# A change to a kernel

A Trainium2 kernel in Tile for eight cores. Each change is traced through the code before it is run; then its result is given, and at the end why.

## The inputs

From the reference program:

~~~python
D_MODEL = 1024
BATCH = 1
SEQ = 256
DEPTH = 1
CHUNK = 64
EPS = 1e-6
MLA_HEADS = D_MODEL // 128
MLA_NOPE = 64
MLA_ROPE = 32
MLA_V = 64
Q_LORA = D_MODEL // 4
KV_LORA = D_MODEL // 8
ROPE_THETA = 10000.0
Q_BLOCK = 128
CA_HEADS = D_MODEL // 128
CA_DIM = 64
CA_LEFT = 8
CA_BAND = (CA_LEFT + 1) * CHUNK
REL_MAX = 256
REL_SIZE = CHUNK + REL_MAX
MIX_WIDTH = MLA_HEADS * MLA_V + CA_HEADS * CA_DIM
IN_WIDTH = Q_LORA + KV_LORA + MLA_ROPE + 3 * CA_HEADS * CA_DIM
N_EXPERTS = 32
TOP_K = 4
D_EXPERT = D_MODEL
SWIGLU_LIMIT = 7.0
SWIGLU_ALPHA = 1.702
ROW_BLOCK = 256
kernel_name = 'hybrid_mla_chunkattn_moe'
_drawn_inputs = setup_float32
def setup_float32(seed: int = 0) -> dict:
    key = jax.random.key(0)
    ks = jax.random.split(key, 24)
    L, D, E, F = DEPTH, D_MODEL, N_EXPERTS, D_EXPERT
    nrm = lambda k, shape, s: jax.random.normal(k, shape, jnp.float32) * s
    gain = lambda k, shape: 1.0 + 0.02 * jax.random.normal(k, shape, jnp.float32)
    return {
        'x': nrm(ks[0], (BATCH, SEQ, D), 1.0),
        'c': nrm(ks[1], (BATCH, D), 1.0),
        'w_ada': nrm(ks[2], (L, D, 6 * D), D ** -0.5),
        'b_ada': nrm(ks[3], (L, 6 * D), 0.02),
        'g_pre_mix': gain(ks[4], (L, D)),
        'g_post_mix': gain(ks[5], (L, D)),
        'g_pre_ffn': gain(ks[6], (L, D)),
        'g_post_ffn': gain(ks[7], (L, D)),
        'w_in': nrm(ks[8], (L, D, IN_WIDTH), D ** -0.5),
        'g_q': gain(ks[9], (L, Q_LORA)),
        'w_qb': nrm(ks[10], (L, Q_LORA, MLA_HEADS * (MLA_NOPE + MLA_ROPE)), Q_LORA ** -0.5),
        'g_kv': gain(ks[11], (L, KV_LORA)),
        'w_kvb': nrm(ks[12], (L, KV_LORA, MLA_HEADS * (MLA_NOPE + MLA_V)), KV_LORA ** -0.5),
        'rel_bias': nrm(ks[13], (L, CA_HEADS, REL_SIZE), 0.5),
        'w_o': nrm(ks[14], (L, MIX_WIDTH, D), MIX_WIDTH ** -0.5),
        'w_router': nrm(ks[15], (L, D, E), D ** -0.5),
        'b_router': nrm(ks[16], (L, E), 0.01),
        'w_gu': nrm(ks[17], (L, E, D, 2 * F), D ** -0.5),
        'b_gu': nrm(ks[18], (L, E, 2 * F), 0.02),
        'w_down': nrm(ks[19], (L, E, F, D), F ** -0.5),
        'b_down': nrm(ks[20], (L, E, D), 0.02),
    }
def setup_float32(seed=0):
    import zlib
    import numpy as np
    out = dict(_drawn_inputs(seed))
    spreads = {}
    factors = {'g_post_ffn': 6.283, 'g_q': 3.543, 'b_gu': 6.095, 'b_down': 8.0}
    for name, (base, spread) in spreads.items():
        noise = np.random.default_rng([zlib.crc32(name.encode()), seed]).standard_normal(out[name].shape)
        drawn = base * np.exp(spread * noise) if base else spread * noise
        out[name] = __import__('jax').numpy.asarray(drawn.astype(out[name].dtype))
    for name, factor in factors.items():
        out[name] = (out[name] * factor).astype(out[name].dtype)
    return out
def setup_inputs():
    return {k: jnp.asarray(v).astype(jnp.bfloat16) for k, v in setup_float32(0).items()}
~~~

## The kernel

This version passes the check below. Parts that the changes do not touch are left out, as marked.

~~~python
import numpy as np
from concourse import bass, mybir
F32 = mybir.dt.float32
F16 = mybir.dt.float16
BF = mybir.dt.bfloat16
ALU = mybir.AluOpType
ACTF = mybir.ActivationFunctionType
AX = mybir.AxisListType
ET = mybir.EngineType
EPS = 1e-6
NS = 128
DEPTH = 3
WA, WB = 10, 3
def input_shard_spec():
    C = ("core_a", "core_b", "hbm")
    return {
        "w_ada": (None, None, C),
        "b_ada": (None, C),
        "rel_bias": (None, C, None),
        "w_qb": (None, None, C),
        "w_kvb": (None, None, C),
        "w_o": (None, None, C),
# ... lines 23 to 27 left out
def _tables():
    half = 16
    inv = 10000.0 ** (-np.arange(half, dtype=np.float64) / half)
    ang = np.arange(256, dtype=np.float64)[None, :] * inv[:, None]
    cos = np.concatenate([np.cos(ang)] * 2, 0)
    sin = np.concatenate([np.sin(ang)] * 2, 0)
    return np.concatenate([cos, sin], 0).astype(np.float32)
def kernel(tc, ins, outs):
    nc = tc.nc
    out = outs[0]
    G = [list(range(8))]
    V, S, T, P, SY = nc.vector, nc.scalar, nc.tensor, nc.gpsimd, nc.sync
# ... lines 40 to 42 left out
    with es:
        cst = es.enter_context(tc.sbuf_pool(name="cst", bufs=1))
        wk = es.enter_context(tc.sbuf_pool(name="wk", bufs=1))
        wp = es.enter_context(tc.sbuf_pool(name="wp", bufs=1))
# ... lines 47 to 50 left out
        def ct(shape, dt, name):
            return cst.tile(shape, dt, name=name)
        cur = [pL]
        OUT = {"modT", "rko", "go", "goT", "x1all", "g2", "A2f", "r2", "hx", "bgT", "bdn", "eq", "ohx", "pg"}
        INL = {"hT", "xT", "gT", "e1", "oT", "ssx", "bada", "brb", "gpo"}
        INA = {"cT", "wada", "gall", "xnT"}
        def wt(shape, dt, name):
            p = wk if name in OUT else pL if name in INL else pA if name in INA else cur[0]
            return p.tile(shape, dt, name=name)
        identf = ct([128, 128], F32, "identf")
        P.memset(identf[:], 0.0)
        P.affine_select(out=identf[:], in_=identf[:], compare_op=ALU.not_equal, fill=1.0, base=0,
                        pattern=[[-1, 128]], channel_multiplier=1)
        identb = ct([128, 128], BF, "identb")
        V.tensor_copy(identb[:], identf[:])
        identh = ct([128, 128], F16, "identh")
        V.tensor_copy(identh[:], identf[:])
        onesf = ct([128, 128], F32, "onesf")
        V.memset(onesf[:], 1.0)
        mhalf = ct([128, 2], F32, "mhalf")
        V.memset(mhalf[:], -0.5)
        onesb = ct([128, 128], BF, "onesb")
        V.memset(onesb[:], 1.0)
        onesh = ct([128, 128], F16, "onesh")
        V.memset(onesh[:], 1.0)
        tri = ct([128, 128], F16, "tri")
        P.affine_select(out=tri[:], in_=onesh[:], compare_op=ALU.is_gt, fill=0.0, base=0,
                        pattern=[[1, 128]], channel_multiplier=-1)
        iota16 = ct([128, 256], F16, "iota16")
        wv = ct([1, 3], F32, "wv")
        P.iota(iota16[:], pattern=[[1, 256]], base=0, channel_multiplier=0, allow_small_or_imprecise_dtypes=True)
        V.tensor_copy(wv[:], iota16[0:1, 1:4])
        selm = ct([48, 8, 16], F32, "selm")
        P.affine_select(out=selm[:], in_=onesf[0:48, :].rearrange("p (c t) -> p c t", t=16),
                        compare_op=ALU.is_equal, fill=0.0, base=-40, pattern=[[-1, 8], [0, 16]],
                        channel_multiplier=1)
        blk = ct([128, 8, 16], F32, "blk")
        t16 = ct([128, 8, 16], F32, "t16")
        P.affine_select(out=t16[:], in_=onesf[:].rearrange("p (c t) -> p c t", t=16), compare_op=ALU.is_equal,
                        fill=0.0, base=0, pattern=[[-16, 8], [-1, 16]], channel_multiplier=1)
        V.tensor_reduce(out=blk[:, 0, :], in_=t16[:].rearrange("p c t -> p t c"), axis=AX.X, op=ALU.add)
        for c in range(1, 8):
            V.tensor_copy(blk[:, c, :], blk[:, 0, :])
        skr = ct([64, 64], F16, "skr")
        P.affine_select(out=skr[:], in_=onesh[0:64, 0:64], compare_op=ALU.is_equal, fill=0.0, base=0,
                        pattern=[[0, 2], [-1, 32]], channel_multiplier=1)
        skr2 = ct([64, 64], F16, "skr2")
        P.affine_select(out=skr2[:], in_=onesh[0:64, 0:64], compare_op=ALU.is_equal, fill=0.0, base=-32,
                        pattern=[[0, 2], [-1, 32]], channel_multiplier=1)
        V.tensor_add(skr[:], skr[:], skr2[:])
        flip = ct([128, 128], BF, "flip")
        flip2 = ct([128, 128], BF, "flip2")
        for f, b in ((flip, -63), (flip2, -191)):
            P.affine_select(out=f[:], in_=onesb[:], compare_op=ALU.is_equal, fill=0.0, base=b,
                            pattern=[[1, 128]], channel_multiplier=1)
        V.tensor_add(flip[:], flip[:], flip2[:])
        mskT = ct([128, 128], BF, "mskT")
        V.memset(mskT[:], 0.0)
        V.memset(mskT[64:128, 0:64], -1e30)
        def warm(t, lhsT, rhs, n):
            for _ in range(n):
                T.matmul(t, lhsT=lhsT, rhs=rhs, start=True, stop=True)
        def after(inst, first):
            tc.add_manual_dep(
                inst.ins, first.ins.name,
                mybir.DependencyInfo(mybir.DependencyClass.NoSync, mybir.DependencyReason.DATA),
                reason="order")
        def rows(ap, n):
            return ap.rearrange("(k p) -> k p", p=128)
        stream = []
        def chain(i, depth):
            if len(stream) >= depth:
                tc.add_manual_dep(
                    i.ins,
                    stream[-depth].ins.name,
                    mybir.DependencyInfo(mybir.DependencyClass.Sync, mybir.DependencyReason.DATA),
                    reason="load depth",
                )
            stream.append(i)
        def ld(out, in_):
            chain(SY.dma_start(out=out, in_=in_), 5)
# ... lines 132 to 159 left out
        BT = wt([128, 256], BF, "BT")
# ... lines 161 to 176 left out
        for r0, n, nm in ((0, 8, "g_pre_mix"), (8, 8, "g_pre_ffn"), (16, 8, "g_post_mix"), (24, 2, "g_q"), (26, 1, "g_kv")):
            P.dma_start(out=gall[r0 : r0 + n, :], in_=rows(ins[nm][0, :], n))
        wgu_t, wdn_t, parts = {}, {}, []
        for e in range(4):
            gu_src = ins["w_gu"][0, e].rearrange("(k p) (g f) -> p k g f", p=128, g=2)
            dn_src = ins["w_down"][0, e].rearrange("(k p) d -> p k d", p=128)
            for j in range(4):
                for g in range(2):
                    parts.append(("gu", e, j, g, gu_src[:, :, g, j * 256 : (j + 1) * 256]))
                parts.append(("dn", e, j, 0, dn_src[:, 2 * j : 2 * j + 2, :]))
        def wtile(shape, kind, e, j):
            if 11 <= e * 4 + j < 13:
                return cur[0].tile(shape, BF, name=f"{kind}{e}{j}")
            return wp.tile(shape, BF, tag=kind, bufs=11, name=f"{kind}{e}{j}")
        def weights(n, after=None):
            for _ in range(n):
                if not parts:
                    return
                kind, e, j, g, src = parts.pop(0)
                if kind == "gu":
                    if g == 0:
                        wgu_t[e, j] = wtile([128, 8, 2, 256], "gu", e, j)
                    i = SY.dma_start(out=wgu_t[e, j][:, :, g, :], in_=src)
                else:
                    wdn_t[e, j] = wtile([128, 2, 1024], "dn", e, j)
                    i = SY.dma_start(out=wdn_t[e, j][:], in_=src)
                if after is not None:
                    tc.add_manual_dep(
                        i.ins,
                        after.ins.name,
                        mybir.DependencyInfo(mybir.DependencyClass.Sync, mybir.DependencyReason.DATA),
                        reason="exchange first",
                    )
                chain(i, DEPTH)
        weights(WA)
        V.memset(tab[0:64, :], 1.0)
        wkr = wt([128, 8, 64], BF, "wkr")
# ... lines 214 to 228 left out
        with tc.psum_pool(name="ps0", bufs=1) as ps:
# ... lines 230 to 236 left out
            for t in range(2):
                pxt = ps.tile([128, 8, 128], BF, name="pxt", tag="pxt", bufs=2)
# ... lines 239 to 243 left out
                prb = ps.tile([128, 128], F32, name="prb", tag="prb", bufs=2)
# ... lines 245 to 258 left out
            pm = ps.tile([128, 6, 2], F32, name="pm")
# ... lines 260 to 265 left out
            pmr = ps.tile([6, 128], F32, name="pmr")
# ... lines 267 to 282 left out
            wm = ps.tile([128, 256], F32, name="wm")
            warm(wm[:], xT[:, 0, 0:128], xT[:, 1, :], 16)
            pgl = ps.tile([128, 28], BF, name="pgl", tag="pgl")
            T.transpose(pgl[:, 0:27], gall[:], identb[0:27, 0:27])
            V.tensor_copy(gT[:], pgl[:, 0:27])
            pmt = ps.tile([128, 48], F32, name="pmt", tag="pmr")
# ... lines 289 to 299 left out
            af = pL.tile([128, 8], F32, name="af")
            V.tensor_tensor(af[:], modT[:, 16:24], gT[:, 16:24], ALU.mult)
            pbg = ps.tile([128, 64], BF, name="pbg", tag="pgl")
# ... lines 303 to 310 left out
        with tc.psum_pool(name="ps1", bufs=1, reuse_waits="tile") as ps:
            zkv = ps.tile([128, 2, 128], F32, name="zkv")
            zc = ps.tile([128, 2, 256], F32, name="zc")
# ... lines 314 to 333 left out
            zk = ps.tile([64, 256], F32, name="zk")
            for k in range(8):
                T.matmul(zk[:], lhsT=wkr[:, k, :], rhs=hT[:, k, :], start=(k == 0), stop=(k == 7))
            pq = ps.tile([128, 256], F32, name="pq", tag="pa", bufs=2)
# ... lines 338 to 343 left out
            pst = ps.tile([128, 2], F32, name="pst", tag="pst")
# ... lines 345 to 352 left out
            zqk = ps.tile([128, 256], F32, name="zqk")
# ... lines 354 to 357 left out
            pkt = ps.tile([128, 256], F16, name="pkt", tag="pa", bufs=2)
# ... lines 359 to 362 left out
            pk = ps.tile([128, 256], F32, name="pk", tag="pa", bufs=2)
# ... lines 364 to 370 left out
            zv = ps.tile([128, 2, 64], F32, name="zv")
# ... lines 372 to 375 left out
            pv = ps.tile([128, 2, 64], F32, name="pv", tag="pst")
# ... lines 377 to 382 left out
            aA = pL.tile([128, 8], F32, name="aA")
            P.tensor_tensor(aA[:], A2f[:], af[:], ALU.mult)
            dga = pL.tile([128, 128], F32, name="dga")
            P.tensor_scalar(dga[:], identf[:], af[:, bass.ds(pid, 1)], None, ALU.mult)
            wru = pL.tile([128, 32], F32, name="wru")
            P.tensor_scalar(wru[:], wr[:, bass.ds(pid, 1), :].rearrange("p o e -> p (o e)"),
                            aA[:, bass.ds(pid, 1)], None, ALU.mult)
            wr2 = pL.tile([128, 8, 32], F32, name="wr2")
            P.tensor_tensor(wr2[:], wr[:], A2f[:].unsqueeze(2).to_broadcast([128, 8, 32]), ALU.mult)
            wrh = pL.tile([128, 8, 64], F16, name="wrh")
            P.tensor_copy(wrh[:, :, 0:32], wr2[:])
            P.tensor_tensor(wrh[:, :, 32:64], wr2[:], wrh[:, :, 0:32], ALU.subtract)
            shh = pL.tile([128, 2, 8], F16, name="shh")
            P.tensor_copy(shh[:, 0, :], modT[:, 24:32])
            P.tensor_tensor(shh[:, 1, :], modT[:, 24:32], shh[:, 0, :], ALU.subtract)
        with tc.psum_pool(name="ps2", bufs=1, reuse_waits="tile") as ps:
            pT = wt([128, 2, 2, 256], F16, "pT")
            po = ps.tile([128, 256], F32, name="po", tag="po")
            nm = wt([128, 2, 2], F32, "nm")
            sm = wt([128, 2, 2], F32, "sm")
            for t in range(2):
                w = 128 * (t + 1)
                ts_ = slice(t * 128, t * 128 + 128)
                for hd in (1, 0):
                    sp = ps.tile([128, 256], F32, name="sp", tag="sp", bufs=2)
# ... lines 408 to 425 left out
                    pp = ps.tile([128, 2, 128], F16, name="pp", tag="pp", bufs=2)
# ... lines 427 to 430 left out
                    for kc in range(t + 1):
                        T.matmul(po[pr, ts_], lhsT=v[:, hd, kc, :], rhs=pT[:, hd, kc, ts_],
                                 start=(kc == 0), stop=(kc == t))
                (S.copy if t == 0 else V.tensor_copy)(oT[:, ts_], po[:, ts_])
            wm2 = ps.tile([128, 256], F32, name="wm2", tag="sp", bufs=2)
            warm(wm2[:], oT[:, 0:128], oT[:], 12)
# ... lines 437 to 439 left out
            oall = wt([128, 8, 256], F16, "oall")
            with tc.collective(replica_groups=G, shared_outs=[oall[:]], sems=1) as cc:
                inc = cc.remote_dma_broadcast_einops(oall[:], oT[:], remote_sem=cc.sems[0], repeat="R p f -> S p R f")
                cc.wait_inc(cc.sems[0], inc, acquire=[oall[:]])
            pab = ps.tile([128, 128], F32, name="pab", tag="vec", bufs=2)
            T.matmul(pab[:], lhsT=onesf[:], rhs=dga[:], start=True, stop=True)
            abc = wt([128, 128], F32, "abc")
            V.tensor_copy(abc[:], pab[:])
            pw = ps.tile([128, 2, 64], F32, name="pw", tag="vec", bufs=2)
# ... lines 449 to 452 left out
            W = wt([128, 2, 32], F32, "W")
            V.tensor_copy(W[:], pw[:, :, 0:32])
            V.tensor_tensor(W[:], pw[:, :, 32:64], W[:], ALU.add)
            pc = ps.tile([128, 32], F32, name="pc", tag="vec", bufs=2)
# ... lines 457 to 462 left out
            pg2 = ps.tile([128, 128], F32, name="pg2", tag="vec", bufs=2)
            T.matmul(pg2[:], lhsT=selm[:].rearrange("p c t -> p (c t)"), rhs=e1[:], start=True, stop=True)
            g2 = wt([128, 128], F32, "g2")
            V.tensor_tensor(g2[:], pg2[:], gpo[:], ALU.mult)
# ... lines 467 to 470 left out
            po2 = ps.tile([128, 2, 128], F32, name="po2")
            for t in range(2):
                for r in range(8):
                    mm = T.matmul(po2[:, t, :], lhsT=oall[:, r, t * 128 : (t + 1) * 128], rhs=wo[:, r, :],
                                  start=(r == 0), stop=(r == 7))
                    if t == 0 and r == 0:
                        weights(WB, after=mm)
            pot = ps.tile([128, 256], F32, name="pot", tag="po")
            for r in range(8):
                T.matmul(pot[:], lhsT=wo[:, r, :], rhs=oall[:, r, :], start=(r == 0), stop=(r == 7))
            V.tensor_tensor(aoh[:], po2[:], abc[:].unsqueeze(1).to_broadcast([128, 2, 128]), ALU.mult)
            for t in range(2):
                S.activation(out=j2[:, t, :], in_=po2[:, t, :], func=ACTF.Square, accum_out=st[:, t, 32:33])
                V.scalar_tensor_tensor(j3[:, t, :], aoh[:, t, :], 2.0, xs[:, t, :], ALU.mult, ALU.mult,
                                       accum_out=st[:, t, 33:34])
            potf = wt([128, 256], F32, "potf")
            S.copy(potf[:], pot[:])
            for t in range(2):
                S.activation(out=j2[:, t, :], in_=aoh[:, t, :], func=ACTF.Square, accum_out=st[:, t, 34:35])
            pu = ps.tile([128, 2, 32], F32, name="pu", tag="vec", bufs=2)
            for t in range(2):
                T.matmul(pu[:, t, :], lhsT=potf[:, t * 128 : (t + 1) * 128], rhs=wru[:], start=True, stop=True)
            V.tensor_copy(st[:, :, 0:32], pu[:])
            wm3 = ps.tile([128, 256], F32, name="wm3", tag="sp", bufs=2)
            warm(wm3[:], aoh[:, 0, :], aoh[:].rearrange("p t d -> p (t d)"), 14)
            stall = wt([128, 8, 70], F32, "stall")
            aoall = wt([128, 2, 1024], F16, "aoall")
            with tc.collective(replica_groups=G, shared_outs=[stall[:], aoall[:]], sems=2) as cc:
                i0 = cc.remote_dma_broadcast_einops(stall[:], st[:].rearrange("p t s -> p (t s)"),
                                                    remote_sem=cc.sems[0], repeat="R p f -> S p R f")
# ... lines 501 to 506 left out
            red = V.tensor_reduce(out=sg[:], in_=sv[:, :, 32:35, :], axis=AX.X, op=ALU.add)
            weights(33 - WA - WB, after=red)
            U = wt([128, 2, 32], F32, "U")
            for t in range(2):
# ... lines 511 to 513 left out
            P.tensor_tensor(r1[:], r1[:], mhalf[:, 0:2], ALU.pow)
            hx = wt([128, 2, 1024], F16, "hx")
            hx0 = V.scalar_tensor_tensor(hx[:, 0, :], aoall[:, 0, :], r1[:, 0:1], x[:, 0, :], ALU.mult, ALU.add)
            m2 = wt([128, 2], F32, "m2")
            P.tensor_tensor(m2[:], sg[:, :, 2], r1[:], ALU.mult)
            P.tensor_tensor(m2[:], m2[:], sg[:, :, 1], ALU.add)
            P.tensor_tensor(m2[:], m2[:], r1[:], ALU.mult)
            P.tensor_tensor(m2[:], m2[:], ssx[:], ALU.add)
            r2 = wt([128, 2], F32, "r2")
            P.tensor_scalar(r2[:], m2[:], 1.0 / 1024, EPS, ALU.mult, ALU.add)
            P.tensor_tensor(r2[:], r2[:], mhalf[:, 0:2], ALU.pow)
            hq = wt([128, 512], F16, "hq")
            P.tensor_scalar(hq[:], aoall[:, 1, 512:1024], r1[:, 1:2], None, ALU.mult)
            P.tensor_tensor(hx[:, 1, 512:1024], hq[:], x[:, 1, 512:1024], ALU.add)
            Lg = wt([128, 2, 32], F32, "Lg")
            for t in range(2):
                V.scalar_tensor_tensor(W[:, t, :], U[:, t, :], r1[:, t : t + 1], W[:, t, :], ALU.mult, ALU.add)
            for t in range(2):
                lgi = V.scalar_tensor_tensor(Lg[:, t, :], W[:, t, :], r2[:, t : t + 1], Cb[:], ALU.mult, ALU.add)
                if t == 0:
                    after(lgi, hx0)
# ... lines 535 to 540 left out
            for t in range(2):
                V.max(m8[:, t, :], Lg[:, t, :])
                V.tensor_scalar(mskh[:, t, :], Lg[:, t, :], m8[:, t, 3:4], None, ALU.is_ge)
            V.tensor_copy(msk[:], mskh[:])
            V.tensor_scalar(nmx[:], m8[:, :, 0], -1.0, None, ALU.mult)
            wm4 = ps.tile([128, 256], F32, name="wm4", tag="sp", bufs=2)
            warm(wm4[:], onesh[:], hx[:, 0, 0:256], 10)
            prk = ps.tile([128, 3, 32], F32, name="prk", tag="vec", bufs=2)
            T.matmul(prk[:, 0, :], lhsT=tri[:], rhs=mskh[:, 0, :], start=True, stop=True)
            T.matmul(prk[:, 1, :], lhsT=onesh[:], rhs=mskh[:, 0, :], start=True, stop=False)
            T.matmul(prk[:, 1, :], lhsT=tri[:], rhs=mskh[:, 1, :], start=False, stop=True)
            T.matmul(prk[:, 2, :], lhsT=onesh[:], rhs=mskh[:, 0, :], start=True, stop=False)
            T.matmul(prk[:, 2, :], lhsT=onesh[:], rhs=mskh[:, 1, :], start=False, stop=True)
            for t in range(2):
                S.activation(out=ex[:, t, :], in_=Lg[:, t, :], func=ACTF.Exp, bias=nmx[:, t : t + 1])
            V.scalar_tensor_tensor(hx[:, 1, 0:512], aoall[:, 1, 0:512], r1[:, 1:2], x[:, 1, 0:512], ALU.mult, ALU.add)
            rk = wt([128, 2, 32], F32, "rk")
            V.scalar_tensor_tensor(rk[:], prk[:, 0:2, :], 1.0, msk[:], ALU.add, ALU.mult)
            rko = wt([128, 2, 4], F32, "rko")
            V.tensor_scalar(rko[:], rk[:, :, bass.ds(pid * 4, 4)], -1.0, None, ALU.add)
            eq = wt([128, 2, 4, 128], F16, "eq")
            ohx = wt([128, 2, 640], F16, "ohx")
            pg = wt([128, 2, 512], F16, "pg")
            for t in range(2):
                for e in range(4):
                    V.tensor_scalar(eq[:, t, e, :], iota16[:, 0:128], rko[:, t, e : e + 1], None, ALU.is_equal)
                S.activation(out=ohx[:, t, 0:192].rearrange("p (e s) -> p e s", e=3), in_=eq[:, t, 0:3, 0:64],
                             func=ACTF.Copy, scale=r2[:, t : t + 1])
                S.activation(out=ohx[:, t, 192:320], in_=eq[:, t, 3, :], func=ACTF.Copy, scale=r2[:, t : t + 1])
            flg = ct([1, 2], mybir.dt.int32, "flg")
            cnt = ct([1, 4], F32, "cnt")
            fj = ct([1, 3], F32, "fj")
            fg = ct([1, 8], F32, "fg")
            one3 = onesf[0:1, 0:3]
            V.tensor_copy(cnt[:], prk[0:1, 2, bass.ds(pid * 4, 4)])
            c3 = cnt[:, 0:3]
            V.scalar_tensor_tensor(fj[:], c3, 64.0, wv[:], ALU.is_gt, ALU.mult, accum_out=fg[:, 0:1])
            V.scalar_tensor_tensor(fj[:], c3, 64.0, one3, ALU.is_gt, ALU.mult, accum_out=fg[:, 1:2])
            V.scalar_tensor_tensor(fj[:], c3, 128.0, one3, ALU.is_gt, ALU.mult, accum_out=fg[:, 2:3])
            V.scalar_tensor_tensor(fj[:], c3, 192.0, one3, ALU.is_gt, ALU.mult, accum_out=fg[:, 3:4])
            V.scalar_tensor_tensor(fg[:, 0:1], fg[:, 2:3], 3.0, fg[:, 0:1], ALU.mult, ALU.add)
            V.scalar_tensor_tensor(fg[:, 0:1], fg[:, 1:2], 1.0, fg[:, 0:1], ALU.is_le, ALU.mult)
            V.tensor_scalar(fg[:, 4:5], fg[:, 2:3], 1.0, 7.0, ALU.min, ALU.add)
            V.scalar_tensor_tensor(fg[:, 4:5], fg[:, 1:2], 1.0, fg[:, 4:5], ALU.is_gt, ALU.mult)
            V.tensor_tensor(fg[:, 0:1], fg[:, 0:1], fg[:, 4:5], ALU.max)
            V.tensor_scalar(fg[:, 3:4], fg[:, 3:4], 0.0, 8.0, ALU.is_gt, ALU.mult)
            V.tensor_tensor(flg[:, 0:1], fg[:, 0:1], fg[:, 3:4], ALU.max)
            V.tensor_scalar(flg[:, 1:2], cnt[:, 3:4], 128.0, None, ALU.is_gt)
            for t in range(2):
                V.scalar_tensor_tensor(ex[:, t, :], ex[:, t, :], 1.0, msk[:, t, :], ALU.mult, ALU.mult,
                                       accum_out=gs[:, t : t + 1])
            V.reciprocal(gs[:], gs[:])
            go = wt([128, 2, 4], F32, "go")
            for t in range(2):
                V.tensor_scalar(go[:, t, :], ex[:, t, bass.ds(pid * 4, 4)], gs[:, t : t + 1], None, ALU.mult)
            goh = wt([128, 2, 4], F16, "goh")
            V.tensor_copy(goh[:], go[:])
            pgt = ps.tile([4, 256], F16, name="pgt", tag="pp", bufs=2)
# ... lines 599 to 605 left out
            x1all = wt([128, 2, 128], F16, "x1all")
            with tc.collective(replica_groups=G, shared_outs=[x1all[:]], sems=1) as cc:
                i2 = cc.remote_dma_broadcast_einops(x1all[:], x1h[:], remote_sem=cc.sems[0],
                                                    rearrange="R (S t) h d -> S (R t) h d")
                cc.wait_inc(cc.sems[0], i2, acquire=[x1all[:]])
        esC.close()
        esL.close()
        wk2 = es.enter_context(tc.sbuf_pool(name="pD", bufs=1, reuse_waits="tile"))
        cur[0] = wk2
        weights(len(parts))
        CE = (ET.PE, ET.Activation, ET.DVE)
        xe = wk2.tile([128, 8, 640], F16, name="xe")
        xev = xe[:].rearrange("p k (a c) -> p k a c", a=2)
        def scale_x(dst, src, kk, act):
            if act:
                S.activation(out=dst, in_=src, func=ACTF.Identity, scale=A2f[:, kk : kk + 1],
                             bias=modT[:, 24 + kk : 25 + kk])
            else:
                V.tensor_scalar(dst, src, A2f[:, kk : kk + 1], modT[:, 24 + kk : 25 + kk], ALU.mult, ALU.add)
        pgTs = []
        with tc.psum_pool(name="ps3a", bufs=1, reuse_waits="tile") as ps:
            for kk in range(8):
                ks = slice(kk * 128, (kk + 1) * 128)
                px = ps.tile([128, 320], F32, name="px", tag="px", bufs=5)
                for t in range(2):
                    T.matmul(px[:], lhsT=hx[:, t, ks], rhs=ohx[:, t, 0:320], start=(t == 0), stop=(t == 1))
                scale_x(xe[:, kk, 0:320], px[:], kk, kk % 2 == 1)
            for t in range(2):
                for e in range(4):
                    V.tensor_scalar(pg[:, t, e * 128 : (e + 1) * 128], eq[:, t, e, :], go[:, t, e : e + 1], None,
                                    ALU.mult)
                S.activation(out=ohx[:, t, 320:512].rearrange("p (e s) -> p e s", e=3), in_=eq[:, t, 0:3, 64:128],
                             func=ACTF.Copy, scale=r2[:, t : t + 1])
            for e in range(4):
                pgp = ps.tile([128, 256], F16, name="pgp", tag="pgp", bufs=3)
                for t in range(2):
                    T.transpose(pgp[:, t * 128 : (t + 1) * 128], pg[:, t, e * 128 : (e + 1) * 128], identh[:])
                g1 = wk2.tile([128, 256], F16, name=f"pgT{e}")
                S.copy(g1[:], pgp[:])
                gd = None
                if e < 3:
                    gd = wk2.tile([128, 256], F16, name=f"pgD{e}")
                    V.tensor_copy(gd[0:64, :], pgp[0:64, :])
                    V.tensor_copy(gd[64:128, :], pgp[0:64, :])
                pgTs.append((g1, gd))
        with tc.psum_pool(name="ps3", bufs=1, reuse_waits="tile") as ps:
            acc = [ps.tile([128, 1024], F32, name=f"acc{t}") for t in range(2)]
            for t in range(2):
                for n in range(2):
                    T.matmul(acc[t][:, n * 512 : (n + 1) * 512], lhsT=goT[:, t * 128 : (t + 1) * 128],
                             rhs=bdn[:, n * 512 : (n + 1) * 512], start=True, stop=False)
            pys = [ps.tile([128, 512], F32, name=f"py{n}") for n in range(2)]
            def gather(oh, w, dst):
                n = 512 // w
                for k0 in range(0, 8, n):
                    px = ps.tile([128, n, w], F32, name="pxo", tag="h", bufs=2)
                    for k in range(n):
                        ks = slice((k0 + k) * 128, (k0 + k + 1) * 128)
                        for t in range(2):
                            T.matmul(px[:, k, :], lhsT=hx[:, t, ks], rhs=oh(t), start=(t == 0), stop=(t == 1))
                    for k in range(n):
                        scale_x(dst(k0 + k), px[:, k, :], k0 + k, k % 2 == 1)
            def expert(e, rhs, pgT, w, js, last):
                half = w == 64
                for j in js:
                    hp = ps.tile([128, 4, w], F32, name="hp", tag="h", bufs=2)
                    gu = wgu_t[e, j]
                    for g in range(2):
                        for i in range(2):
                            for k in range(8):
                                r = rhs(k)
                                o = hp[:, g * 2 + i, :]
                                if len(r.shape) == 3:
                                    o = o.rearrange("p (a s) -> p a s", a=2)
                                T.matmul(o, lhsT=gu[:, k, g, i * 128 : (i + 1) * 128], rhs=r,
                                         start=(k == 0), stop=(k == 7))
                    gt = wk2.tile([128, 2, w], F32, name="gt", tag="gt", bufs=2)
                    up = wk2.tile([128, 2, w], F32, name="up", tag="up", bufs=2)
                    th = wk2.tile([128, 2, w], F32, name="thx", tag="thx", bufs=2)
                    ac = wk2.tile([128, 2, w], F16, name="ac", tag="ac", bufs=3)
                    for i in range(2):
                        m = e * 16 + j * 2 + i
                        V.tensor_scalar(gt[:, i, :], hp[:, i, :], bgT[:, m : m + 1], 7.0, ALU.add, ALU.min)
                    S.activation(out=th[:], in_=gt[:], func=ACTF.Tanh, scale=0.851)
                    for i in range(2):
                        m = e * 16 + 8 + j * 2 + i
                        V.tensor_scalar(up[:, i, :], hp[:, 2 + i, :], bgT[:, m : m + 1], 8.0, ALU.add, ALU.min)
                    V.scalar_tensor_tensor(gt[:], th[:], 1.0, gt[:], ALU.add, ALU.mult)
                    V.scalar_tensor_tensor(ac[:], up[:], -6.0, gt[:], ALU.max, ALU.mult)
                    for i in range(2):
                        for n in range(2):
                            o = pys[0][n * 64 : (n + 1) * 64, :] if half else pys[n][:]
                            T.matmul(o, lhsT=ac[:, i, :], rhs=wdn_t[e, j][:, i, n * 512 : (n + 1) * 512],
                                     start=(j == 0 and i == 0), stop=(j == 3 and i == 1))
                if js[-1] != 3:
                    return
                y = wk2.tile([128, 1024], F16, name="y", tag="ysb", bufs=2)
                if half:
                    S.activation(out=y[:, 0:256], in_=pys[0][:, 0:256], func=ACTF.Copy, scale=0.5)
                    V.tensor_scalar(y[:, 256:512], pys[0][:, 256:512], 0.5, None, ALU.mult)
                else:
                    S.activation(out=y[:, 0:512], in_=pys[0][:], func=ACTF.Copy, scale=0.5)
                    V.tensor_scalar(y[:, 512:1024], pys[1][:], 0.5, None, ALU.mult)
                for t in range(2):
                    for n in range(2):
                        o = acc[t][:, n * 512 : (n + 1) * 512]
                        ts_ = slice(t * 128, (t + 1) * 128)
                        if half:
                            hs = slice(n * 64, (n + 1) * 64)
                            T.matmul(o, lhsT=pgT[hs, ts_], rhs=y[hs, 0:512], start=False, stop=last)
                        else:
                            T.matmul(o, lhsT=pgT[:, ts_], rhs=y[:, n * 512 : (n + 1) * 512], start=False, stop=last)
            ALL = (0, 1, 2, 3)
            def overflow(e, s0, w):
                oo = wk2.tile([128, 2, w], F16, name="oo", tag="oo", bufs=1)
                og = wk2.tile([128, 2, w], F16, name="og", tag="og", bufs=1)
                for t in range(2):
                    V.tensor_scalar(oo[:, t, :], iota16[:, s0 : s0 + w], rko[:, t, e : e + 1], r2[:, t : t + 1],
                                    ALU.is_equal, ALU.mult)
                    V.tensor_scalar(og[:, t, :], iota16[:, s0 : s0 + w], rko[:, t, e : e + 1], go[:, t, e : e + 1],
                                    ALU.is_equal, ALU.mult)
                xo = wk2.tile([128, 8, w], F16, name="xo", tag="xo", bufs=1)
                gather(lambda t: oo[:, t, :], w, lambda k: xo[:, k, :])
                pgp = ps.tile([128, 256], F16, name="pgpo", tag="h", bufs=2)
                for t in range(2):
                    T.transpose(pgp[0:w, t * 128 : (t + 1) * 128], og[:, t, :], identh[:])
                g1 = wk2.tile([128, 256], F16, name="pgTo", tag="pgTo", bufs=1)
                for h in range(128 // w):
                    S.copy(g1[h * w : (h + 1) * w, :], pgp[0:w, :])
                expert(e, lambda k: xo[:, k, :], g1, w, ALL, False)
            def run(e, tier):
                if tier == 64:
                    expert(e, lambda k: xev[:, k, 0, e * 64 : e * 64 + 64], pgTs[e][1], 64, ALL, False)
                    return
                es_ = slice(320 + e * 64, 384 + e * 64)
                gather(lambda t: ohx[:, t, es_], 64, lambda k: xe[:, k, es_])
                expert(e, lambda k: xev[:, k, :, e * 64 : e * 64 + 64], pgTs[e][0], 128, ALL, False)
                if tier > 128:
                    overflow(e, 128, tier - 128)
            def one(pos, tier):
                return tuple(tier if q == pos else 64 for q in range(3))
            TIERS = [(64,) * 3] + [one(q, 128) for q in range(3)] + [one(q, 192) for q in range(3)]
            TIERS += [(128,) * 3, (256,) * 3]
            ov3 = nc.values_load(flg[0:1, 1:2], engines=CE, min_val=0, max_val=1)
            idx = {en: nc.values_load(flg[0:1, 0:1], engines=(en,), min_val=0, max_val=8) for en in CE}
            tc.switch_hint(idx, 9, "first")
            for a in tc.Switch(idx, 9, hint="first"):
                for e in range(3):
                    run(e, TIERS[a][e])
            with tc.If(ov3 > 0, preferred_fallthrough_block=False):
                overflow(3, 128, 128)
            x3 = lambda k: xe[:, k, 192:320]
            expert(3, x3, pgTs[3][0], 128, ALL, True)
            fs = wp.tile([128, 2, 1024], BF, tag="gu", bufs=11, name="fs")
            fr = wp.tile([128, 8, 2, 128], BF, tag="gu", bufs=11, name="fr")
            fa = wp.tile([128, 2, 1024], BF, tag="gu", bufs=11, name="fa")
            with tc.collective(replica_groups=G, shared_outs=[fr[:]], sems=2) as cc:
                inc = []
                for h in range(2):
                    S.copy(fs[:, h, 0:512], acc[h][:, 0:512])
                    V.tensor_copy(fs[:, h, 512:1024], acc[h][:, 512:1024])
                    inc.append(cc.remote_dma_broadcast_einops(
# ... lines 768 to 771 left out
            wm5 = ps.tile([128, 512], F32, name="wm5", tag="h", bufs=2)
# ... lines 773 to 779 left out
            with tc.collective(replica_groups=G, shared_outs=[fa[:]], sems=2) as cc:
                inc = []
                for h in range(2):
                    pf = ps.tile([128, 128], F32, name="pf", tag="h", bufs=2)
                    for r in range(8):
                        T.matmul(pf[:], lhsT=identb[:], rhs=fr[:, r, h, :], start=(r == 0), stop=(r == 7))
                    S.activation(out=jf[:, h, :], in_=pf[:], func=ACTF.Square, accum_out=fsq[:, h : h + 1])
                    V.tensor_tensor(ff[:, h, :], pf[:], g2[:], ALU.mult)
                    pfs = ps.tile([128, 1], F32, name="pfs", tag="h", bufs=2)
                    T.matmul(pfs[:], lhsT=blk[:].rearrange("p c t -> p (c t)"), rhs=fsq[:, h : h + 1],
                             start=True, stop=True)
                    V.tensor_scalar(rf[:, h : h + 1], pfs[:], 1.0 / 1024, EPS, ALU.mult, ALU.add)
                    P.tensor_tensor(rf[:, h : h + 1], rf[:, h : h + 1], mhalf[:, 0:1], ALU.pow)
# ... lines 793 to 802 left out
~~~

## The check

Each version is built for the chip and then run in the instruction-level simulator with its race detector on. The run must end, and the outputs must be finite and agree with the reference within bounds. A version can fail by a data race, a semaphore race, a deadlock, NaN or inf, wrong values, a read of memory that it has not written, or a refusal by the build. The simulator fills memory that was never written with NaN and refuses most reads of bytes that still belong to an earlier tile. Tile gives a tile its slot at its first write; tiles of one tag take their slots in the order in which the code first writes them, while other ready work may be reordered; a deadlock over slots is found when the kernel is built.

## Change 1, to the kernel above

~~~diff
--- before.py
+++ after.py
@@ -77,9 +77,11 @@
         P.affine_select(out=tri[:], in_=onesh[:], compare_op=ALU.is_gt, fill=0.0, base=0,
                         pattern=[[1, 128]], channel_multiplier=-1)
         iota16 = ct([128, 256], F16, "iota16")
-        wv = ct([1, 3], F32, "wv")
+        wv = ct([1, 8], F32, "wv")
         P.iota(iota16[:], pattern=[[1, 256]], base=0, channel_multiplier=0, allow_small_or_imprecise_dtypes=True)
-        V.tensor_copy(wv[:], iota16[0:1, 1:4])
+        V.tensor_copy(wv[:, 0:4], iota16[0:1, 0:4])
+        for q in range(4):
+            V.memset(wv[:, 4 + q : 5 + q], float(1 << q))
         selm = ct([48, 8, 16], F32, "selm")
         P.affine_select(out=selm[:], in_=onesf[0:48, :].rearrange("p (c t) -> p c t", t=16),
                         compare_op=ALU.is_equal, fill=0.0, base=-40, pattern=[[-1, 8], [0, 16]],
@@ -559,33 +561,33 @@
             rko = wt([128, 2, 4], F32, "rko")
             V.tensor_scalar(rko[:], rk[:, :, bass.ds(pid * 4, 4)], -1.0, None, ALU.add)
             eq = wt([128, 2, 4, 128], F16, "eq")
-            ohx = wt([128, 2, 640], F16, "ohx")
+            ohx = wt([128, 2, 512], F16, "ohx")
             pg = wt([128, 2, 512], F16, "pg")
             for t in range(2):
                 for e in range(4):
                     V.tensor_scalar(eq[:, t, e, :], iota16[:, 0:128], rko[:, t, e : e + 1], None, ALU.is_equal)
-                S.activation(out=ohx[:, t, 0:192].rearrange("p (e s) -> p e s", e=3), in_=eq[:, t, 0:3, 0:64],
+                S.activation(out=ohx[:, t, 0:256].rearrange("p (e s) -> p e s", e=4), in_=eq[:, t, :, 0:64],
                              func=ACTF.Copy, scale=r2[:, t : t + 1])
-                S.activation(out=ohx[:, t, 192:320], in_=eq[:, t, 3, :], func=ACTF.Copy, scale=r2[:, t : t + 1])
             flg = ct([1, 2], mybir.dt.int32, "flg")
             cnt = ct([1, 4], F32, "cnt")
-            fj = ct([1, 3], F32, "fj")
+            fj = ct([1, 4], F32, "fj")
             fg = ct([1, 8], F32, "fg")
-            one3 = onesf[0:1, 0:3]
+            one4 = onesf[0:1, 0:4]
             V.tensor_copy(cnt[:], prk[0:1, 2, bass.ds(pid * 4, 4)])
-            c3 = cnt[:, 0:3]
-            V.scalar_tensor_tensor(fj[:], c3, 64.0, wv[:], ALU.is_gt, ALU.mult, accum_out=fg[:, 0:1])
-            V.scalar_tensor_tensor(fj[:], c3, 64.0, one3, ALU.is_gt, ALU.mult, accum_out=fg[:, 1:2])
-            V.scalar_tensor_tensor(fj[:], c3, 128.0, one3, ALU.is_gt, ALU.mult, accum_out=fg[:, 2:3])
-            V.scalar_tensor_tensor(fj[:], c3, 192.0, one3, ALU.is_gt, ALU.mult, accum_out=fg[:, 3:4])
-            V.scalar_tensor_tensor(fg[:, 0:1], fg[:, 2:3], 3.0, fg[:, 0:1], ALU.mult, ALU.add)
-            V.scalar_tensor_tensor(fg[:, 0:1], fg[:, 1:2], 1.0, fg[:, 0:1], ALU.is_le, ALU.mult)
-            V.tensor_scalar(fg[:, 4:5], fg[:, 2:3], 1.0, 7.0, ALU.min, ALU.add)
-            V.scalar_tensor_tensor(fg[:, 4:5], fg[:, 1:2], 1.0, fg[:, 4:5], ALU.is_gt, ALU.mult)
-            V.tensor_tensor(fg[:, 0:1], fg[:, 0:1], fg[:, 4:5], ALU.max)
-            V.tensor_scalar(fg[:, 3:4], fg[:, 3:4], 0.0, 8.0, ALU.is_gt, ALU.mult)
-            V.tensor_tensor(flg[:, 0:1], fg[:, 0:1], fg[:, 3:4], ALU.max)
-            V.tensor_scalar(flg[:, 1:2], cnt[:, 3:4], 128.0, None, ALU.is_gt)
+            fs_ = [fg[:, q : q + 1] for q in range(8)]
+            n64, n128, n192, p128, b64, u, q_, z = fs_
+            for lim, w_, o in ((64.0, wv[:, 4:8], b64), (64.0, one4, n64), (128.0, one4, n128),
+                               (128.0, wv[:, 0:4], p128), (192.0, one4, n192)):
+                V.scalar_tensor_tensor(fj[:], cnt[:], lim, w_, ALU.is_gt, ALU.mult, accum_out=o)
+            V.tensor_tensor(u, n64, n192, ALU.add)
+            V.tensor_scalar(u, u, 1.0, 4.0, ALU.is_gt, ALU.mult)
+            V.tensor_tensor(q_, u, p128, ALU.add)
+            V.tensor_scalar(q_, q_, 16.0, None, ALU.add)
+            V.scalar_tensor_tensor(q_, n128, 0.0, q_, ALU.is_gt, ALU.mult)
+            V.tensor_tensor(q_, q_, b64, ALU.max)
+            V.tensor_scalar(z, n128, 1.0, 24.0, ALU.is_gt, ALU.mult)
+            V.tensor_tensor(q_, q_, z, ALU.max)
+            V.tensor_scalar(flg[:, 0:1], q_, 24.0, None, ALU.min)
             for t in range(2):
                 V.scalar_tensor_tensor(ex[:, t, :], ex[:, t, :], 1.0, msk[:, t, :], ALU.mult, ALU.mult,
                                        accum_out=gs[:, t : t + 1])
@@ -612,9 +614,9 @@
         esL.close()
         wk2 = es.enter_context(tc.sbuf_pool(name="pD", bufs=1, reuse_waits="tile"))
         cur[0] = wk2
-        weights(len(parts))
+        weights(6)
         CE = (ET.PE, ET.Activation, ET.DVE)
-        xe = wk2.tile([128, 8, 640], F16, name="xe")
+        xe = wk2.tile([128, 8, 512], F16, name="xe")
         xev = xe[:].rearrange("p k (a c) -> p k a c", a=2)
         def scale_x(dst, src, kk, act):
             if act:
@@ -626,15 +628,15 @@
         with tc.psum_pool(name="ps3a", bufs=1, reuse_waits="tile") as ps:
             for kk in range(8):
                 ks = slice(kk * 128, (kk + 1) * 128)
-                px = ps.tile([128, 320], F32, name="px", tag="px", bufs=5)
+                px = ps.tile([128, 256], F32, name="px", tag="px", bufs=5)
                 for t in range(2):
-                    T.matmul(px[:], lhsT=hx[:, t, ks], rhs=ohx[:, t, 0:320], start=(t == 0), stop=(t == 1))
-                scale_x(xe[:, kk, 0:320], px[:], kk, kk % 2 == 1)
+                    T.matmul(px[:], lhsT=hx[:, t, ks], rhs=ohx[:, t, 0:256], start=(t == 0), stop=(t == 1))
+                scale_x(xe[:, kk, 0:256], px[:], kk, kk % 2 == 1)
             for t in range(2):
                 for e in range(4):
                     V.tensor_scalar(pg[:, t, e * 128 : (e + 1) * 128], eq[:, t, e, :], go[:, t, e : e + 1], None,
                                     ALU.mult)
-                S.activation(out=ohx[:, t, 320:512].rearrange("p (e s) -> p e s", e=3), in_=eq[:, t, 0:3, 64:128],
+                S.activation(out=ohx[:, t, 256:512].rearrange("p (e s) -> p e s", e=4), in_=eq[:, t, :, 64:128],
                              func=ACTF.Copy, scale=r2[:, t : t + 1])
             for e in range(4):
                 pgp = ps.tile([128, 256], F16, name="pgp", tag="pgp", bufs=3)
@@ -642,11 +644,9 @@
                     T.transpose(pgp[:, t * 128 : (t + 1) * 128], pg[:, t, e * 128 : (e + 1) * 128], identh[:])
                 g1 = wk2.tile([128, 256], F16, name=f"pgT{e}")
                 S.copy(g1[:], pgp[:])
-                gd = None
-                if e < 3:
-                    gd = wk2.tile([128, 256], F16, name=f"pgD{e}")
-                    V.tensor_copy(gd[0:64, :], pgp[0:64, :])
-                    V.tensor_copy(gd[64:128, :], pgp[0:64, :])
+                gd = wk2.tile([128, 256], F16, name=f"pgD{e}")
+                V.tensor_copy(gd[0:64, :], pgp[0:64, :])
+                V.tensor_copy(gd[64:128, :], pgp[0:64, :])
                 pgTs.append((g1, gd))
         with tc.psum_pool(name="ps3", bufs=1, reuse_waits="tile") as ps:
             acc = [ps.tile([128, 1024], F32, name=f"acc{t}") for t in range(2)]
@@ -734,28 +734,37 @@
                     S.copy(g1[h * w : (h + 1) * w, :], pgp[0:w, :])
                 expert(e, lambda k: xo[:, k, :], g1, w, ALL, False)
             def run(e, tier):
+                last = e == 3
                 if tier == 64:
-                    expert(e, lambda k: xev[:, k, 0, e * 64 : e * 64 + 64], pgTs[e][1], 64, ALL, False)
+                    expert(e, lambda k: xev[:, k, 0, e * 64 : e * 64 + 64], pgTs[e][1], 64, ALL, last)
                     return
-                es_ = slice(320 + e * 64, 384 + e * 64)
+                es_ = slice(256 + e * 64, 320 + e * 64)
                 gather(lambda t: ohx[:, t, es_], 64, lambda k: xe[:, k, es_])
-                expert(e, lambda k: xev[:, k, :, e * 64 : e * 64 + 64], pgTs[e][0], 128, ALL, False)
                 if tier > 128:
                     overflow(e, 128, tier - 128)
+                expert(e, lambda k: xev[:, k, :, e * 64 : e * 64 + 64], pgTs[e][0], 128, ALL, last)
             def one(pos, tier):
-                return tuple(tier if q == pos else 64 for q in range(3))
-            TIERS = [(64,) * 3] + [one(q, 128) for q in range(3)] + [one(q, 192) for q in range(3)]
-            TIERS += [(128,) * 3, (256,) * 3]
-            ov3 = nc.values_load(flg[0:1, 1:2], engines=CE, min_val=0, max_val=1)
-            idx = {en: nc.values_load(flg[0:1, 0:1], engines=(en,), min_val=0, max_val=8) for en in CE}
-            tc.switch_hint(idx, 9, "first")
-            for a in tc.Switch(idx, 9, hint="first"):
-                for e in range(3):
+                return tuple(tier if q == pos else 64 for q in range(4))
+            tail = list(parts)
+            assert len(tail) == 9
+            TIERS = [tuple(128 if a >> q & 1 else 64 for q in range(4)) for a in range(16)]
+            TIERS += [tuple(192 if q == p else 64 for q in range(4)) for p in range(4)]
+            TIERS += [tuple(256 if q == p else 128 for q in range(4)) for p in range(4)]
+            TIERS += [(256,) * 4]
+            NA = len(TIERS)
+            idx = {en: nc.values_load(flg[0:1, 0:1], engines=(en,), min_val=0, max_val=NA - 1) for en in CE}
+            tc.switch_hint(idx, NA, "first")
+            for a in tc.Switch(idx, NA, hint="first"):
+                for e in range(4):
                     run(e, TIERS[a][e])
-            with tc.If(ov3 > 0, preferred_fallthrough_block=False):
-                overflow(3, 128, 128)
-            x3 = lambda k: xe[:, k, 192:320]
-            expert(3, x3, pgTs[3][0], 128, ALL, True)
+                    if e == 0:
+                        for kind, e_, j, g, src in tail:
+                            if kind == "gu":
+                                wgu_t[e_, j] = wgu_t[0, j - 1]
+                                S.dma_start(out=wgu_t[e_, j][:, :, g, :], in_=src)
+                            else:
+                                wdn_t[e_, j] = wdn_t[0, j - 1]
+                                S.dma_start(out=wdn_t[e_, j][:], in_=src)
             fs = wp.tile([128, 2, 1024], BF, tag="gu", bufs=11, name="fs")
             fr = wp.tile([128, 8, 2, 128], BF, tag="gu", bufs=11, name="fr")
             fa = wp.tile([128, 2, 1024], BF, tag="gu", bufs=11, name="fa")
~~~

### Trace

1. The diff, in order.
 - `wv` grows to [1, 8]: columns 0:4 from `iota16`, 4:8 by four memsets.
 - `ohx` shrinks from 640 to 512 columns; its first half now takes slots 0:64 of all four experts.
 - The flag arithmetic is rewritten over four counts, in the eight columns of `fg`; `flg[:, 1:2]` is no longer written.
 - `weights(6)` replaces `weights(len(parts))`, and `xe` shrinks to 512 columns.
 - In `ps3a`, `px` becomes 256 wide, the second activation covers four experts, and `pgD3` is new.
 - `run` takes expert 3 and puts `overflow` ahead of the main `expert` call.
 - The Switch has 25 cases over four experts. Nine `S.dma_start` per case write into the tiles of `wgu_t[0, 0..2]` and `wdn_t[0, 0..2]`. The `If` and the later `expert(3, ...)` go.

2. `wv`. `V.tensor_copy(wv[:, 0:4], iota16[0:1, 0:4])` gives 0, 1, 2, 3, after the `P.iota` that writes them. The memsets give 1, 2, 4, 8 in columns 4 to 7. All eight columns are written before `wv[:, 4:8]` and `wv[:, 0:4]` are read. The growth is 20 bytes.

3. The flag operands. `fg` is unpacked as n64=0, n128=1, n192=2, p128=3, b64=4, u=5, q_=6, z=7. The five `scalar_tensor_tensor` lines write 4, 0, 1, 3 and 2 through `accum_out`; `u`, `q_` and `z` are written by an instruction before any reads them. `fj`, `cnt` and both weight rows are [1, 4]. All operands are in SBUF on partition 0, so two tensor inputs start in one quadrant, which avoids the Vector-engine hang described in the Trainium skill ("VectorE: DVE Perf Modes").

4. The flag values by hand.
 - No count above 128: `(n128 > 0) * q_` is 0, so the index is b64, 0 to 15. `TIERS[a]` gives 128 where bit q is set, which agrees with the weights 1, 2, 4, 8.
 - One count above 128 at position p, others at most 64, not above 192: n64+n192 = 1, u = 0, index 16+p, tier 192 at p. Covered.
 - The same with count above 192: the sum is 2, u = 4, index 20+p, tier 256 at p and 128 elsewhere.
 - One above 128 and another above 64: sum at least 2, index 20+p. Covered.
 - Two or more above 128: z = 24, and `q_` can reach 16+4+6 = 26, but `ALU.min` with 24 cuts it. Case 24 is `(256,) * 4`.
 There are 16+4+4+1 = 25 entries, so `NA - 1` = 24 bounds the load. A count cannot exceed 256 tokens.

5. Is the unwritten `flg[:, 1:2]` read? `values_load` names only `flg[0:1, 0:1]`, and the `ov3` load is removed. No printed line reads it.

6. `ohx` and `xe` columns. `ohx[:, t, 0:256]` viewed as (e=4, s=64) matches `eq[:, t, :, 0:64]`, [128, 4, 64]. Columns 256:512 take `eq[:, t, :, 64:128]`. `xev` splits 512 into a=2, c=256, so for e=3 block 0 is 192:256 and block 1 is 448:512. `es_` for e=3 is 448:512, and for e=0 is 256:320. The upper half of `xe` is read only on tiers above 64, where `gather` in the same `run` has written it. For tier 64 only block 0 is read, written in `ps3a` by `scale_x(xe[:, kk, 0:256], ...)`.

7. PSUM. In `ps3a`, five `px` of 1 KiB (padded to one bank) and three `pgp` make 8 banks. In `ps3`, `acc` takes 4, `pys` 2 and `h` 2, as before. For e=3, `gd` copies partitions 0:64 of `pgp` to 0:64 and 64:128, both starting on quadrant boundaries.

8. SBUF. `xe` loses 8*128*2 = 2048 bytes per partition, and `pgD3` adds 512. `ohx` loses 512. Allocation falls.

9. Accumulation. `acc` is opened by the `bdn` matmuls with `start=True` for each 512-column bank; everything later uses `start=False`. Does any matmul come after `stop=True`? `last` is e == 3, and `overflow` passes False and now precedes the main `expert` call, so expert 3's final combine closes the group. In `pys`, each expert call restarts at j=0, i=0. In the half form n=0 writes partitions 0 to 63 and n=1 partitions 64 to 127 of one bank: two different quadrant pairs, so one start does not clear the other's bits under the Trainium skill ("PSUM — Partial Sum Buffer").

10. The parts count. 4*4*3 = 48. Printed calls pop 10, 3 and 20, that is 33, or 11 groups of three. `weights(6)` pops groups 11 and 12, which are (2,3) and (3,0); `wtile` places exactly those in `cur[0]`. Nine remain: (3,1), (3,2), (3,3). `assert len(tail) == 9` holds.

11. The tail destinations. For j=1, `wgu_t[3, 1] = wgu_t[0, 0]`; for j=3, `wgu_t[0, 2]`. Shapes are alike: [128, 8, 256] slices and [128, 2, 1024]. The loop runs when `e == 0`, after `run(0, ...)`. Is any expert-0 read still to come in that case? Both `overflow(0, ...)` and the main expert are inside `run(0, ...)`, so none. Experts 1 and 2 use groups 4 to 11, and `wgu_t[3, 0]` is its own tile. `wgu_t[0, *]` is never rebound, so case 24 traces the same addresses as case 0.

12. Are those DMAs ordered with the matmuls? Issue on the Activation queue proves nothing about PE completion. But the destinations are tile slices: the write-after-read on expert 0's matmuls and the read-after-write of expert 3's matmuls are tracked accesses, so Tile emits the waits. The DMA is plain, HBM to SBUF, same dtype, from ACT, which is legal HWDGE and an engine in `CE`. Each side splits over 128 partitions, far under the descriptor limit.

13. Can the ACT queue block itself? The DMA waits on expert 0's matmuls, whose `Tanh` and `y` activations precede it in trace order and are its upstream dependencies. No cycle follows.

14. Exclusive cases. Case 1 reads `wgu_t[0, 0]` for expert 0 although case 0's trace has overwritten it. At run time one case executes, so the bytes are the SY load's. Every case issues the same nine DMAs. How Tile joins DMA semaphores at the end of a case is not shown; the Trainium skill does not say.

15. Slots. `gu` has eleven tiles before `fs`, `fr` and `fa`, which need three releases. Expert accesses to group 0 end inside the Switch, and these three are first written after it. `oo`, `og`, `xo` and `pgTo` have one buffer and are consumed within each `overflow`, so four overflows in case 24 follow in order.

16. Weighing. No printed line gives a fault: indices, tiers, shapes and banks all close. The riskiest new access is `S.dma_start(out=wgu_t[e_, j][:, :, g, :], in_=src)` over expert 0's weights, closed by its place after `run(e, TIERS[a][e])` on a tracked tile. DMA inside Switch cases, and 25 cases instead of 9, leave some doubt about the builder. The forecast is a pass.

Verdict before the run: it passes the check (chance of passing: 73 in 100).

### Result

The version passed the check.

## Why change 1 passed

A near version deadlocked:

~~~text
concourse.bass_interp.DeadlockException: Deadlock detected!
Tile gu31_1261 (needed by I-1262, InstDMACopy from kernel.py::765) is waiting for a slot of tag 'gu' of pool 'wp' (bufs=11); all of that tag's slots are held by gu00_210, gu01_215, gu02_220, gu03_225, gu10_691, gu11_758, gu12_763, gu13_768, gu20_773, gu21_778, gu22_783.
Tile dn31_1264 (needed by I-1265, InstDMACopy from kernel.py::768) is waiting for a slot of tag 'dn' of pool 'wp' (bufs=11); all of that tag's slots are held by dn00_213, dn01_218, dn02_223, dn03_689, dn10_756, dn11_761, dn12_766, dn13_771, dn20_776, dn21_781, dn22_786.
[cut]
~~~

From that version to this one:

~~~diff
--- before.py
+++ after.py
@@ -761,9 +761,8 @@
                         for kind, e_, j, g, src in tail:
                             if kind == "gu":
-                                if g == 0:
-                                    wgu_t[e_, j] = wtile([128, 8, 2, 256], "gu", e_, j)
+                                wgu_t[e_, j] = wgu_t[0, j - 1]
                                 S.dma_start(out=wgu_t[e_, j][:, :, g, :], in_=src)
                             else:
-                                wdn_t[e_, j] = wtile([128, 2, 1024], "dn", e_, j)
+                                wdn_t[e_, j] = wdn_t[0, j - 1]
                                 S.dma_start(out=wdn_t[e_, j][:], in_=src)
             fs = wp.tile([128, 2, 1024], BF, tag="gu", bufs=11, name="fs")
~~~

The weak place is the last nine weight loads, now issued inside each arm of `tc.Switch(idx, NA, hint="first")`. The bound `wgu_t[e_, j] = wgu_t[0, j - 1]`, with its `wdn_t` twin, keeps it right. No new tile is asked for: expert 3's weights overwrite expert 0's tiles, and `S.dma_start` stands after `run(0, ...)`. Tile therefore has only to order writes after expert 0's reads and before expert 3's.

The near version called `wtile` there. Groups 0 to 10 hold all eleven slots of tags `gu` and `dn`; groups 11 and 12 go to `cur[0]`. The message shows `gu31_1261` and `dn31_1264` waiting while `gu00_210` to `gu22_783`, and the matching `dn` tiles, hold every slot. The rule, from the message and Tile's description: a new tile of a full tag needs a release, and a release depends on all accessors of the old tile. Every arm reads `gu00`, and an arm cannot yield to later work, so the release likely cannot come before the first arm's loads need it; the message lists holders, not the blocking access.

In the starting kernel `weights(len(parts))` stood outside the Switch and `expert(3, x3, ...)` after it, which likely let those slots come free in between. Chip behaviour of the pass: not run.

The trace in hindsight. The forecast was right. Steps 10, 11 and 15 decided it: 10+3+20 parts fill eleven groups, six more fill (2,3) and (3,0), nine remain, and those reuse the tiles of `wgu_t[0, 0..2]` after expert 0's last read. One clause of step 13 is false, without effect: the `y` activations of the main `expert(0, ...)` call read `pys` after the down matmuls, so they are not upstream of the loads, which wait for the matmuls that read the `gu` and `dn` tiles; the step's conclusion stands. The trace did not name the slot deadlock that a fresh `wtile` in an arm brings. Step 14 left open how Tile joins DMA semaphores after an arm, and step 16 doubted 25 cases with DMAs inside; the pass shows that neither was a fault in the build or the simulator, and does not show how the join is made. Step 12's waits rested on Tile's tracking of tile accesses, which the pass bears out.

To carry over. When loads move into Switch arms, count the slots of their tag: if all are held by tiles that every arm still reads, a new tile of that tag inside an arm can deadlock, while rewriting an existing tile after its last read in the arm needs only ordering.
